# A change to a kernel

A Trainium2 kernel in raw Bass for eight cores. Each change is traced through the code before it is run; then its result is given, and at the end why.

## The inputs

From the reference program:

~~~python
D_MODEL = 1024
BATCH = 8
SEQ = 2048
DEPTH = 4
DEC_BATCH = 128
DEC_SEQ = 4
PAST_LEN = 16384
PAGE_SIZE = 128
N_AB = (DEPTH + 1) // 2
N_C = DEPTH // 2
D_POOL = D_MODEL // 2
POOL_WINDOWS = (2, 4, 8, 16)
N_POOL_GROUPS = len(POOL_WINDOWS)
POOL_GROUP = D_POOL // N_POOL_GROUPS
POOL_HIST = max(POOL_WINDOWS) - 1
D_GMLP = D_MODEL // 2
GMLP_CHUNK = 128
H_GMLP = 4
GMLP_HEAD = D_GMLP // H_GMLP
D_IN_AB = D_POOL + 2 * D_GMLP
D_MIX_AB = D_POOL + D_GMLP
D_CONV = D_MODEL
CONV_WIDTH = 31
CONV_HIST = CONV_WIDTH - 1
D_FF = 4 * D_MODEL
EPS = 1e-6
kernel_name = 'pool_gmlp_conformer_hybrid_step'
def setup_inputs(seed: int = 0) -> dict:
    key = jax.random.key(seed)
    ks = jax.random.split(key, 24)
    f32 = jnp.float32
    def nrm(k, shape, s):
        return s * jax.random.normal(k, shape, f32)
    return {
        'x_prompt': nrm(ks[0], (BATCH, SEQ, D_MODEL), 1.0),
        'x_sample': nrm(ks[1], (DEC_BATCH, DEC_SEQ, D_MODEL), 1.0),
        'state_pool': nrm(ks[2], (N_AB, DEC_BATCH, POOL_HIST, D_POOL), 1.0),
        'state_conv': nrm(ks[3], (N_C, DEC_BATCH, CONV_HIST, D_CONV), 0.5),
        'norm_mix': 1.0 + nrm(ks[4], (DEPTH, D_MODEL), 0.02),
        'norm_ffn': 1.0 + nrm(ks[5], (DEPTH, D_MODEL), 0.02),
        'norm_final': 1.0 + nrm(ks[6], (D_MODEL,), 0.02),
        'ab_w_in': nrm(ks[7], (N_AB, D_MODEL, D_IN_AB), D_MODEL ** -0.5),
        'ab_pool_w': nrm(ks[8], (N_AB, N_POOL_GROUPS, POOL_GROUP, POOL_GROUP), POOL_GROUP ** -0.5),
        'ab_pool_scale': 1.0 + nrm(ks[9], (N_AB, D_POOL), 0.02),
        'ab_ln_g': 1.0 + nrm(ks[10], (N_AB, D_GMLP), 0.02),
        'ab_ln_b': nrm(ks[11], (N_AB, D_GMLP), 0.02),
        'ab_ws': nrm(ks[12], (N_AB, H_GMLP, GMLP_CHUNK, GMLP_CHUNK), GMLP_CHUNK ** -0.5),
        'ab_bs': 1.0 + nrm(ks[13], (N_AB, H_GMLP, GMLP_CHUNK), 0.02),
        'ab_w_out': nrm(ks[14], (N_AB, D_MIX_AB, D_MODEL), D_MIX_AB ** -0.5),
        'c_w_pw1': nrm(ks[15], (N_C, D_MODEL, 2 * D_CONV), D_MODEL ** -0.5),
        'c_w_dw': nrm(ks[16], (N_C, CONV_WIDTH, D_CONV), CONV_WIDTH ** -0.5),
        'c_b_dw': nrm(ks[17], (N_C, D_CONV), 0.02),
        'c_ln_g': 1.0 + nrm(ks[18], (N_C, D_CONV), 0.02),
        'c_ln_b': nrm(ks[19], (N_C, D_CONV), 0.02),
        'c_w_pw2': nrm(ks[20], (N_C, D_CONV, D_MODEL), D_CONV ** -0.5),
        'ffn_w1': nrm(ks[21], (DEPTH, D_MODEL, D_FF), D_MODEL ** -0.5),
        'ffn_w2': nrm(ks[22], (DEPTH, D_FF, D_MODEL), D_FF ** -0.5),
    }
~~~

## The kernel

This version passes the check below. Parts that the changes do not touch are left out, as marked.

~~~python
import numpy as np
import concourse.bass as bass
import concourse.mybir as mybir
from concourse.bass_utils import run_bass_kernel_spmd
F32 = mybir.dt.float32
BF16 = mybir.dt.bfloat16
U8 = mybir.dt.uint8
AF = mybir.ActivationFunctionType
ALU = mybir.AluOpType
NCORES = 8
D = 1024
SEQ = 2048
NS = 64
NSEQ = 16
NTOK = SEQ + NS
DEPTH = 4
EPS = 1e-6
CW = 31
PAGE = 8192
NB = 64
# ... lines 21 to 27 stand in the diff
PC_NFIN = 64
PC_PSCALE = 72
PC_BDW = 80
PC_CLG = 208
# ... lines 32 to 41 left out
    def up(self, key, by=1):
        self.n += by
        self.points[key] = self.n
        return self.sem, by
    def at(self, key):
        return self.sem, self.points.get(key, 0) if self.points.get("counting") else self.points[key]
# ... lines 48 to 51 left out
    def wait_ge(self, sem, val):
        if val > self.seen.get(sem.name, 0):
            self.seen[sem.name] = val
            self.e.wait_ge(sem, val)
# ... lines 56 to 60 left out
    def take(self, key, freed, b=None):
# ... lines 62 to 64 left out
        before = self.freed.get(b)
# ... lines 66 to 72 left out
def write_program(tables):
# ... lines 74 to 98 left out
    w_pw2_d = din("c_w_pw2", [2, D, D])
# ... lines 100 to 109 left out
    PE, ACT, DVE, POOL, SP = (Engine(e) for e in (nc.tensor, nc.scalar, nc.vector, nc.gpsimd, nc.sync))
    def signal(name):
        return Signal(nc, name, tables.setdefault(name, {"counting": True}))
    d_const, d_blk = signal("d_const"), signal("d_blk")
    d_x = [signal("d_x%d" % i) for i in range(6)]
    d_abp, d_ws, d_hist, d_st, d_gv, d_old = (signal(n) for n in ("d_abp", "d_ws", "d_hist", "d_st", "d_gv", "d_old"))
    d_lnbc = signal("d_lnbc")
    d_w = [[signal("d_w%d_%d" % (s, j)) for j in range(2)] for s in range(4)]
    d_hc, d_shs, d_gl, d_pw2, d_sos = (signal(n) for n in ("d_hc", "d_shs", "d_gl", "d_pw2", "d_sos"))
    d_wP = [signal("d_wP%d" % j) for j in range(2)]
    d_sh = [[signal("d_sh%d_%d" % (c, j)) for j in range(2)] for c in range(8)]
    d_ev = [signal("d_ev%d" % j) for j in range(NEV)]
    d_y = signal("d_y")
    ssum = signal("ssum")
    hacc, oacc = signal("hacc"), signal("oacc")
    vacc, aacc, uacc, macc, gacc, pacc, rsum = (signal(n) for n in ("vacc", "aacc", "uacc", "macc", "gacc", "pacc", "rsum"))
    sacc, cacc, conv, lsum, csum = (signal(n) for n in ("sacc", "cacc", "conv", "lsum", "csum"))
    squared, logged, rooted = signal("squared"), signal("logged"), signal("rooted")
    relued, vgelu, acopied, ugelu, vlog, vroot, pmixed = (
# ... lines 129 to 134 stand in the diff
    halo, summed, zeroed = signal("halo"), signal("summed"), signal("zeroed")
    def sb(name, shape, dt=F32):
        return nc.alloc_sbuf_tensor(name, list(shape), dt)
    X = sb("X", [128, 8, NTOK])
    A = sb("A", [128, 8 * NTOK], BF16)
    Av = A[:].rearrange("p (c t) -> p c t", t=NTOK)
    ring = sb("ring", [128, 4, PAGE], BF16)
    pcols = sb("pcols_sb", [128, PC_N])
# ... lines 143 to 151 stand in the diff
    def wview(off, shape, dt):
        n = int(np.prod(shape)) * (4 if dt == F32 else 2)
        assert off % 4 == 0 and off + n <= WORKB, (off, n)
        ap = work[:, off:off + n].bitcast(dt)
        if len(shape) == 2:
            return ap.rearrange("p (a b) -> p a b", b=shape[1])
        if len(shape) == 3:
            return ap.rearrange("p (a b c) -> p a b c", b=shape[1], c=shape[2])
        return ap
    def rview(s, off, k, n):
        return ring[:, s, off:off + k * n].rearrange("p (k n) -> p k n", n=n)
    def pc(col):
        return pcols[:, col:col + 1]
    hids = [wview(20480 + 8192 * j, [8, 512], BF16) for j in range(2)]
    rbs = [wview(36864 + 2048 * j, [512], F32) for j in range(2)]
    Cst = wview(0, [4, 128], F32)
    wmT, wmTs = wview(2048, [4, 128], BF16), wview(3072, [4, 64], BF16)[0:64]
    invcnt = wview(3584, [4, 16], F32)
    zb = wview(3840, [4, 512], BF16)
    maskT, bdmask = wview(3840, [128], F32), wview(4352, [64], F32)[0:64]
    u_s, tmp_s = wview(5888, [4, NS], F32), wview(6912, [4, NS], F32)
    a_ext, as_ext = wview(7936, [4, 15 + 512], F32), wview(7936, [4, NSEQ, 19], F32)
    a_cmp = wview(16368, [4, NS], F32)
    vf = wview(17392, [4, 512], F32)
    lng_bc, lnb_bc = vf[:, 1, :], vf[:, 2, :]
    pbufs = [wview(25584 + 2108 * j, [527], F32) for j in range(2)]
    tmp = wview(29800, [512], F32)
    u = wview(31848, [4, 512], F32)
# ... lines 180 to 198 stand in the diff
    stage = ring[:, 2:4, :].rearrange("p a (c q s) -> p (a c) q s", q=8, s=SEQ // 8)
    Dv = ring[:].rearrange("p a n -> p (a n)").bitcast(F32).rearrange("p (c q s) -> p c q s", q=8, s=SEQ // 8)
    VA, U, OUT = 1, 2, 3
    PW1 = (0, 1)
# ... lines 203 to 208 left out
    def ps_mean(t):
        return 4 + 2 * (t % 2)
# ... lines 211 to 249 left out
    def x_ready(key, half=1):
# ... lines 251 to 258 left out
    def oct_(ap):
        return ap.rearrange("p (s q) -> p q s", q=8)
    def by8(ap):
        return ap.rearrange("p (q s) -> p q s", q=8)
    def smp(ap):
        return ap.rearrange("p (c t) -> p c t", t=NS)
    def cv(c, t):
        return Dv[:, c, :, 64 * t:64 * t + 64]
    def conv_landed(eng, l, blk):
        for j in range(NEV):
            eng.wait_ge(*d_ev[j].at((l, max(b for b in range(blk + 1) if b % NEV == j))))
    def last_x(l, t):
        return ("o", l - 1, 3, t, 7)
    def sp_program():
# ... lines 273 to 275 left out
        SP.e.dma_start(out=pcols[:], in_=pcols_d).then_inc(*d_const.up("pcols", 16))
# ... lines 277 to 299 left out
            SP.wait_ge(*d_st.at((l, "s")))
        for l in (1, 3):
            SP.wait_ge(*d_gl.at((l, "p")))
        SP.wait_ge(*d_old.at(3))
    def sp_ab_params(l):
        i = l // 2
        if l > 0:
            SP.wait_ge(*csum.at(("p", l - 1, 3, 7)))
        for dst, src in ((Cst, bs_d[i].partition_broadcast(128)), (maskT, maskT_d), (bdmask, bdmask_d),
                         (invcnt, invcnt_d)):
            SP.e.dma_start(out=dst, in_=src).then_inc(*d_abp.up(l, 16))
    def sp_ab(l):
        i = l // 2
        SP.e.dma_start(out=nps_old[i], in_=sp_tm[i, :, 4:15, :]).then_inc(*d_old.up(l, 16))
        SP.wait_ge(*vnorm.at((l, 3, 3)))
        SP.e.dma_start(out=lng_bc, in_=lng_d[i].partition_broadcast(128)).then_inc(*d_lnbc.up(l, 16))
        SP.e.dma_start(out=lnb_bc, in_=lnb_d[i].partition_broadcast(128)).then_inc(*d_lnbc.up(l, 16))
# ... lines 317 to 327 left out
        SP.e.dma_start(out=nps_new[i].rearrange("(c p) t -> p c t", p=128), in_=a_cmp).then_inc(*d_st.up((l, "s"), 16))
        SP.wait_ge(*vnorm.at((l, 4, "gv")))
        SP.e.dma_start(out=gv[i], in_=vf[:NS, 0, :]).then_inc(*d_gv.up(l, 16))
    def sp_c(l):
        i = l // 2
        SP.e.dma_start(out=ncs_old[i], in_=sc_tm[i, :, 4:30, :]).then_inc(*d_old.up(l, 16))
        SP.wait_ge(*glu.at((l, 4, 7)))
        SP.e.dma_start(out=ncs_new[i], in_=gl).then_inc(*d_gl.up((l, "s"), 16))
        SP.wait_ge(*stgs.at(l))
        SP.wait_ge(*zeroed.at((l, "new")))
        with nc.allow_non_contiguous_dma(reason="16 new columns"):
            for q in range(4):
                for ii in range(8):
                    SP.e.dma_start(out=gsP[q:128:8, ii:NB:8, 4, :],
                                   in_=stg_s[16 * ii:16 * ii + 16, :, q, :]).then_inc(*d_shs.up(l, 16))
        for c in range(8):
            shuffle_in(SP, 0, l, c, 0, NSH)
        SP.wait_ge(*glu.at((l, "new", 7)))
        with nc.allow_non_contiguous_dma(reason="small state rows"):
            SP.e.dma_start(out=ncp[i], in_=gl[:, :, 0:32]).then_inc(*d_gl.up((l, "p"), 16))
        for blk in range(NB):
# ... lines 349 to 356 left out
            SP.e.dma_start(out=Dv[16 * ii:16 * ii + 16, c, :, :], in_=evs[blk % NEV]).then_inc(*d_ev[blk % NEV].up((l, blk), 16))
# ... lines 358 to 363 left out
    def load(page, j, key, dst, src):
        POOL.e.dma_start(out=dst, in_=src).then_inc(*d_w[page][j].up(key, 16))
# ... lines 366 to 386 left out
    def pool_program():
# ... lines 388 to 394 left out
        POOL.e.dma_start(out=blk8[:], in_=blk8_d.rearrange("p (c r) -> p c r", r=8)).then_inc(*d_blk.up("blk", 16))
        for l in range(DEPTH):
            (pool_ab if l % 2 == 0 else pool_c)(l)
            if l % 2 == 0:
# ... lines 399 to 403 left out
                POOL.wait_ge(*pacc.at(("p", l, 4, 7)))
                load_w2(l, 1)
            else:
                POOL.wait_ge(*silued.at((l, 3, 3)))
                load_w1(l, 0)
                POOL.wait_ge(*silued.at((l, 3, 5)))
                load_w2(l, 0)
                POOL.wait_ge(*silued.at((l, 3, 7)))
# ... lines 412 to 415 left out
            for q in (2, 3):
                POOL.wait_ge(*hacc.at((l, q - 2, 4, 7)))
                load_w1(l, q)
                POOL.wait_ge(*oacc.at(("o", l, q - 2, 4, 7)))
                load_w2(l, q)
            if l + 1 < DEPTH:
# ... lines 422 to 427 left out
                POOL.wait_ge(*oacc.at(("o", l, 2, 4, 7)))
                if l % 2 == 0:
                    load_pw1(l + 1, 1)
                else:
                    load_u(l + 1)
                    POOL.wait_ge(*hacc.at((l, 3, 4, 7)))
                    load_out(l + 1)
                    POOL.wait_ge(*oacc.at(("o", l, 3, 4, 7)))
                    load_w1(l + 1, 0)
    def pool_ws(l):
        i = l // 2
        if l > 0:
            POOL.wait_ge(*csum.at(("p", l - 1, 3, 7)))
        POOL.e.dma_start(out=wmT, in_=wsT_d[i].rearrange("h s t -> s h t")).then_inc(*d_ws.up(l, 16))
        POOL.e.dma_start(out=wmTs, in_=wsTs_d[i].rearrange("h s t -> s h t")).then_inc(*d_ws.up(l, 16))
    def pool_ab(l):
        if l > 0:
            POOL.wait_ge(*csum.at(("p", l - 1, 3, 7)))
        POOL.e.memset(a_ext[:, :, 0:15], 0.0).then_inc(*halo.up((l, 0)))
        for T in range(5):
            if T < 4:
                POOL.wait_ge(*halo.at((l, T)))
            else:
                POOL.wait_ge(*d_hist.at(l))
            for g in range(4):
# ... lines 453 to 459 left out
                else:
                    cur, L = as_ext[:, g], 19
                    fin, *bufs = [b[:, 0:NSEQ * 19].rearrange("p (s l) -> p s l", l=19)
# ... lines 463 to 478 left out
    def shuffle_in(eng, j, l, c, i0, i1):
        eng.wait_ge(*glu.at((l, 3, c)))
# ... lines 481 to 483 left out
    def load_wP(l, c):
        POOL.e.dma_start(out=wPs[c % 2], in_=wP_d[l // 2, :, 8 * c:8 * c + 8, :]).then_inc(*d_wP[c % 2].up((l, c), 16))
    def pool_c(l):
        i = l // 2
        POOL.wait_ge(*oacc.at(("o", l - 1, 3, 4, 7)))
        POOL.wait_ge(*hid.at((l - 1, 3, 4, 7)))
        POOL.wait_ge(*d_gv.at(l - 1))
        POOL.e.memset(gsP[:, :, 4, :], 0.0).then_inc(*zeroed.up((l, "new")))
        POOL.e.memset(gluP[:, :, 0:HALO], 0.0).then_inc(*zeroed.up((l, "halo")))
        POOL.e.dma_start(out=gsP[:, :, 0:4, :], in_=scP[i]).then_inc(*d_hc.up(l, 16))
        load_wP(l, 0)
        load_wP(l, 1)
# ... lines 496 to 505 stand in the diff
        pe_norm(("a", 0, 0))
        for l in range(DEPTH):
            (pe_ab if l % 2 == 0 else pe_c)(l)
            pe_ffn(l)
    def pe_take(key, sig, point, b=None):
        b, before = banks.take(key, (sig, point), b)
        if before:
            PE.wait_ge(*before[0].at(before[1]))
        return b
    def pe_norm(key):
        n = TILES[key[2]].n
        b = pe_take(("n",) + key, logged, key)
        PE.wait_ge(*added.at(key))
        PE.e.matmul(psum[:, b, :n], lhsT=ones_b[:], rhs=norm_dst(key)[:, 0, :], start=True, stop=True).then_inc(*ssum.up(key))
    def mm8(out, lhs, rhs):
        for k in range(8):
            ins = PE.e.matmul(out, lhsT=lhs(k), rhs=rhs(k), start=(k == 0), stop=(k == 7), skip_group_check=True)
        return ins
    def pe_project(acc, key, w, ti):
        t = TILES[ti]
        for o in range(8):
            if ti < 4 or o == 0:
                b = pe_take(key + (o if ti < 4 else 7,), xnew, key + (o if ti < 4 else 7,))
            cols = psum[:, b, :] if ti < 4 else smp(psum[:, b, :])[:, o, :]
            ins = mm8(cols, lambda k: w[:, k, o * 128:(o + 1) * 128], lambda k: Av[:, k, t.x0:t.x0 + t.n])
            if ti < 4 or o == 7:
                ins.then_inc(*acc.up(key + (o,)))
    def pe_ffn(l):
        def hidden(q, ti):
            t, p, key = TILES[ti], w1_page(l, q), ffn_norm(l, q, ti)
            w1 = rview(p, 0, 8, 1024)
            for j in range(8):
# ... lines 538 to 548 left out
                ins = mm8(cols, lambda k: w1[:, k, j * 128:(j + 1) * 128], lambda k: Av[:, k, t.x0:t.x0 + t.n])
                if ti < 4 or j == 7:
                    ins.then_inc(*hacc.up((l, q, ti, j)))
        def outer(q, ti, key=None):
# ... lines 553 to 557 left out
            for o in range(8):
# ... lines 559 to 564 left out
                ins = mm8(cols, lambda k: w2[:, k, o * 128:(o + 1) * 128], lambda k: hb[:, k, :t.n])
                if ti < 4 or o == 7:
                    ins.then_inc(*oacc.up(point))
# ... lines 568 to 580 left out
    def pe_ab_gate(l, T):
        PE.wait_ge(*vnorm.at((l, T, 3 if T < 4 else "z")))
        for hd in range(4):
            if T < 4:
                b = pe_take(("g", l, T, hd), gpart, (l, T, hd))
                for k2 in range(4):
                    ins = PE.e.matmul(psum[:, b, 128 * k2:128 * k2 + 128], lhsT=zb[:, k2, hd * 128:(hd + 1) * 128],
                                      rhs=wmT[:, hd, :], start=(k2 == 0), stop=(k2 == 3), skip_group_check=True)
                ins.then_inc(*gacc.up((l, T, hd)))
# ... lines 590 to 592 left out
            ins = PE.e.matmul(smp(psum[:, b, :])[:, hd, :], lhsT=zb[:NS, 0, hd * 128:(hd + 1) * 128], rhs=wmTs[:, hd, :],
                              start=(hd == 0), stop=(hd == 3), skip_group_check=True)
            if hd == 3:
                ins.then_inc(*gacc.up((l, 4, 3)))
    def pe_ab_mix(l, T):
        t, pw = TILES[T], rview(U, 4096, 4, 128)
        PE.wait_ge(*d_w[U][1].at((l, "u")))
        for g in range(4):
# ... lines 601 to 603 left out
            ins = PE.e.matmul(psum[:, b, :] if T < 4 else smp(psum[:, b, :])[:, g, :], lhsT=pw[:, g, :],
                              rhs=Av[:, g, t.x0:t.x0 + t.n], start=True, stop=True, skip_group_check=True)
            ins.then_inc(*macc.up((l, T, g)))
    def pe_ab(l):
        w_v, w_a, w_u = rview(VA, 0, 8, 512), rview(VA, 4096, 8, 512), rview(U, 0, 8, 512)
        def four(acc, name, freed, T, w, mix=False):
            t = TILES[T]
            for c in range(4):
                if mix and c == 2 and T < 4:
                    pe_ab_mix(l, T - 1)
                if T < 4:
                    b = pe_take((name, l, T, c), freed, (l, T, c))
                elif c == 0:
                    b = pe_take((name, l, 4, 3), freed, (l, "cmp") if freed is acopied else (l, 4, 3))
                cols = psum[:, b, :] if T < 4 else smp(psum[:, b, :])[:, c, :]
                ins = mm8(cols, lambda k: w[:, k, c * 128:(c + 1) * 128], lambda k: Av[:, k, t.x0:t.x0 + t.n])
                if T < 4 or c == 3:
                    ins.then_inc(*acc.up((l, T, c)))
            if mix and T == 4:
                pe_ab_mix(l, 3)
        def proj(ti, key=None):
# ... lines 625 to 630 left out
        for T in range(5):
# ... lines 632 to 656 left out
    def pe_c(l):
        w_c, w_s = rview(PW1[0], 0, 8, D), rview(PW1[1], 0, 8, D)
        for ti in MIXT:
            t, h = TILES[ti], norm_dst(("c", l, ti))
            for c in range(8):
                if ti in C_NORM and c == 5:
                    pe_norm(("c", l, C_NORM[ti]))
                if ti < 4:
                    b1 = pe_take(("c", l, ti, c), glu, (l, ti, c) if ti < 3 else (l, "new", c))
                    b2 = pe_take(("s", l, ti, c), sigm, (l, ti, c))
                elif c == 0:
                    b1 = pe_take(("c", l, 4, 7), glu, (l, 4, 7))
                    b2 = pe_take(("s", l, 4, 7), sigm, (l, 4, 7))
# ... lines 670 to 674 left out
                ins = mm8(o2, lambda k: w_s[:, k, c * 128:(c + 1) * 128], lambda k: h[:, k, :])
                if ti < 4 or c == 7:
                    ins.then_inc(*sacc.up((l, ti, c)))
                ins = mm8(o1, lambda k: w_c[:, k, c * 128:(c + 1) * 128], lambda k: h[:, k, :])
                if ti < 4 or c == 7:
                    ins.then_inc(*cacc.up((l, ti, c)))
# ... lines 681 to 687 stand in the diff
                            skip_group_check=True)
                PE.wait_ge(*convsq.at((l, t, c)))
                PE.e.matmul(psum[:, ps_sq(t), :], lhsT=mean_b[:], rhs=sqb[t % 2], start=(c == 0), stop=(c == 7),
                            skip_group_check=True).then_inc(*lsum.up((l, t, c)))
        PE.wait_ge(*zeroed.at((l, "halo")))
        PE.wait_ge(*d_hc.at(l))
        PE.wait_ge(*d_shs.at(l))
        for blk in range(NB):
            c = blk // 8
            if blk % 8 == 0:
                PE.wait_ge(*d_sh[c][0].at((l, NSH - 1)))
                PE.wait_ge(*d_sh[c][1].at((l, 7)))
            if blk % 2 == 0:
                b = pe_take(("cv", l, blk // 2), convw, (l, blk + 1), blk // 2 % 3)
# ... lines 702 to 708 stand in the diff
            for d in range(ND):
# ... lines 710 to 746 stand in the diff
        act_squares(("a", 0, 0), 0)
        act_squares(("a", 0, 0), 1)
        act_root(("a", 0, 0))
        for l in range(DEPTH):
# ... lines 751 to 762 left out
    def act_log(key):
        n = TILES[key[2]].n
        ACT.wait_ge(*ssum.at(key))
        if key in norm_before:
            ACT.wait_ge(*normed.at(norm_before[key] + (7,)))
        ACT.e.activation(out=norm_rt(key)[:, :n], in_=psum[:, banks.of[("n",) + key], :n], func=AF.Ln, scale=1.0 / D,
                         bias=eps_t[:, 0:1]).then_inc(*logged.up(key))
    def act_exp(key):
        ACT.wait_ge(*logged.at(key))
        ACT.e.activation(out=norm_rt(key), in_=norm_rt(key), func=AF.Exp, scale=-0.5).then_inc(*rooted.up(key))
# ... lines 773 to 777 left out
        for n, (q, ti, j) in enumerate(evictions):
# ... lines 779 to 803 left out
    def act_ab_mix(l, T):
        t = TILES[T]
        for g in range(4):
            ACT.wait_ge(*macc.at((l, T, g)))
            ps = psum[:, banks.of["m", l, T, g], :] if T < 4 else smp(psum[:, banks.of["m", l, 4, 3], :])[:, g, :]
            ACT.e.activation(out=Av[:, g, t.x0:t.x0 + t.n], in_=ps, func=AF.Identity, scale=pc(PC_PSCALE + l // 2 * 4 + g)
                             ).then_inc(*pmixed.up((l, T, g)))
    def act_ab(l):
        ACT.wait_ge(*d_const.at("pcols"))
        def gelu_u(T):
            for c in range(4) if T < 4 else [3]:
# ... lines 815 to 819 left out
                if T < 4:
                    out, ps = u[:, c, :], psum[:, banks.of["u", l, T, c], :]
                else:
                    out, ps = u_s, smp(psum[:, banks.of["u", l, 4, 3], :])[:, 0:4, :]
                ACT.e.activation(out=out, in_=ps, func=AF.Gelu).then_inc(*ugelu.up((l, T, c)))
        for T in range(5):
# ... lines 826 to 837 left out
            if T == 4:
# ... lines 839 to 842 left out
                ps = smp(psum[:, banks.of["a", l, 4, 3], :])[:, 0:4, :]
                ACT.e.activation(out=as_ext[:, :, :, 15:19], in_=ps.rearrange("p c (s j) -> p c s j", j=4), func=AF.Copy
                                 ).then_inc(*acopied.up((l, 4)))
                ACT.e.activation(out=a_cmp, in_=ps, func=AF.Copy).then_inc(*acopied.up((l, "cmp")))
# ... lines 847 to 871 left out
    def act_c(l):
        i = l // 2
        n = 0
        for ti in MIXT:
            for c in range(8) if ti < 4 else [7]:
# ... lines 877 to 884 left out
                if n >= 2:
                    ACT.wait_ge(*glu.at(gates[n - 2]))
                ps, sg = psum[:, banks.of["s", l, ti, c], :], sgs[n % 2]
                ACT.e.activation(out=by8(sg) if ti < 4 else sg, in_=oct_(ps) if ti < 4 else ps, func=AF.Sigmoid
                                 ).then_inc(*sigm.up((l, ti, c)))
                gates = (gates if n else []) + [(l, ti, c) if ti < 3 or ti == 4 else (l, "new", c)]
# ... lines 891 to 893 left out
            if ti == 4:
                ACT.wait_ge(*glu.at((l, 4, 7)))
                ACT.e.activation(out=stg_s, in_=gl.rearrange("p c (s q) -> p c q s", q=4), func=AF.Copy
                                 ).then_inc(*stgs.up(l))
        def squares(c, pair):
            for t in pair:
                if c or t >= 2:
                    ACT.wait_ge(*lsum.at((l, t, c - 1) if c else (l, t - 2, 7)))
                ACT.e.activation(out=by8(sqb[t % 2]), in_=cv(c, t), func=AF.Square).then_inc(*convsq.up((l, t, c)))
        for blk in range(NB):
            ACT.wait_ge(*conv.at((l, blk | 1)))
# ... lines 905 to 915 stand in the diff
        squares(7, (0, 1))
# ... lines 917 to 923 stand in the diff
                ACT.wait_ge(*cstat.at((l, t)))
                ACT.e.activation(out=rs[t % 2], in_=rs[t % 2], func=AF.Ln, bias=eps_t[:, 0:1]).then_inc(*clog.up((l, t)))
            for t in tiles:
# ... lines 927 to 938 stand in the diff
            squares(c, (2, 3))
# ... lines 940 to 967 stand in the diff
    def dve_program():
        DVE.e.memset(ones_b[:], 1.0).then_inc(*ready.up("ones"))
        DVE.e.memset(mean_b[:], 1.0 / D).then_inc(*ready.up("mean"))
        DVE.e.memset(eps_t[:], EPS).then_inc(*ready.up("eps"))
        dve_add_chunks(("a", 0, 0))
# ... lines 973 to 979 left out
    def dve_ws(l):
        DVE.wait_ge(*d_abp.at(l))
        DVE.wait_ge(*d_ws.at(l))
        DVE.e.tensor_tensor(out=wmT, in0=wmT, in1=maskT.unsqueeze(1).to_broadcast([128, 4, 128]), op=ALU.mult
                            ).then_inc(*ready.up(("wmT", l)))
        DVE.e.tensor_tensor(out=wmTs, in0=wmTs, in1=bdmask.unsqueeze(1).to_broadcast([64, 4, 64]), op=ALU.mult
                            ).then_inc(*ready.up(("ws", l)))
    def dve_add_chunks(key):
        sq = norm_dst(key)
        DVE.wait_ge(*squared.at(key + (8,)))
        for w in (4, 2, 1):
            if w < 4:
                DVE.wait_ge(*added.at(key + (2 * w,)))
            DVE.e.tensor_tensor(out=sq[:, 0:w, :], in0=sq[:, 0:w, :], in1=sq[:, w:2 * w, :], op=ALU.add
                                ).then_inc(*added.up(key + (w,) if w > 1 else key))
    def dve_apply(key, c):
# ... lines 996 to 1000 left out
        DVE.e.scalar_tensor_tensor(out=out, in0=x, scalar=pc(norm_gain(key) + c), in1=r, op0=ALU.mult, op1=ALU.mult
                                   ).then_inc(*normed.up(key + (c,)))
    def dve_add(sig, key, ti):
        t, o = TILES[ti], key[-1]
        DVE.wait_ge(*sig.at(key))
        ps = psum[:, banks.of[key], :]
        if ti < 4:
# ... lines 1008 to 1013 stand in the diff
            if q == 0:
                DVE.wait_ge(*xnew.at(("p", l, ti, 7)))
# ... lines 1016 to 1024 stand in the diff
                t, key = TILES[ti], ffn_norm(l, q, ti)
                hb = hids[(5 * q + ti) % 2]
                for j in range(8) if ti < 4 else [7]:
                    DVE.wait_ge(*relued.at((l, q, ti, j)))
                    if q or ti > 1:
                        m = 5 * q + ti - 2
                        DVE.wait_ge(*oacc.at(("o", l, m // 5, m % 5, 7)))
                    DVE.e.tensor_tensor(out=hb[:, j, :] if ti < 4 else hb[:, :, :NS],
                                        in0=psum[:, banks.of["h", l, q, ti, j], :] if ti < 4 else smp(psum[:, banks.of["h", l, q, ti, j], :]),
                                        in1=rbs[n % 2] if ti < 4 else smp(rbs[n % 2]), op=ALU.mult).then_inc(*hid.up((l, q, ti, j)))
# ... lines 1035 to 1059 left out
    def dve_ab_gate(l, T):
        i, t = l // 2, TILES[T]
        for hd in range(4):
            DVE.wait_ge(*gacc.at((l, T, hd if T < 4 else 3)))
            DVE.wait_ge(*ready.at(("cst", l)))
            if T < 4:
                ps, cst, out = psum[:, banks.of["g", l, T, hd], :].rearrange("p (k t) -> p k t", t=128), Cst[:, hd, :], tmp
                cst, out = cst.unsqueeze(1).to_broadcast([128, 4, 128]), tmp.rearrange("p (k t) -> p k t", t=128)
                to, uu = tmp, u[:, hd, :]
            else:
                ps = smp(psum[:, banks.of["g", l, 4, 3], :])[:, hd, :].rearrange("p (s j) -> p s j", j=4)
# ... lines 1071 to 1083 left out
    def dve_ab_pooled(l, T):
        t = TILES[T]
        DVE.wait_ge(*uacc.at((l, T, 3)))
        for g in range(4):
# ... lines 1088 to 1090 left out
            if T == 4:
                fin = fin[:, 0:NSEQ * 19].rearrange("p (s l) -> p s l", l=19)
                DVE.e.scalar_tensor_tensor(out=po.rearrange("p (s j) -> p s j", j=4), in0=fin[:, :, 15:19],
                                           scalar=1.0 / (2 << g), in1=as_ext[:, g, :, 15:19], op0=ALU.mult,
                                           op1=ALU.subtract).then_inc(*pooledr.up((l, T, g)))
                continue
            DVE.e.scalar_tensor_tensor(out=po, in0=fin[:, 15:527], scalar=1.0 / (2 << g), in1=a_ext[:, g, 15:527],
                                       op0=ALU.mult, op1=ALU.subtract
                                       ).then_inc(*pooledr.up((l, T, g, "mean") if T == 0 else (l, T, g)))
            if T == 0:
                DVE.wait_ge(*pooledr.at((l, 0, g, "mean")))
# ... lines 1102 to 1106 left out
    def dve_ab(l):
        i = l // 2
        for T in range(5):
# ... lines 1110 to 1123 left out
            for k2 in range(ns):
                if T:
                    DVE.wait_ge(*gacc.at((l, T - 1, 3)))
                DVE.e.tensor_scalar(out=zb[:m, k2, :], in0=vf[:m, k2, :], scalar1=mv[:m, k2, 0:1], scalar2=vr[:m, k2:k2 + 1],
                                    op0=ALU.subtract, op1=ALU.mult).then_inc(*vnorm.up((l, T, k2) if T < 4 else (l, T, "z")))
            if T == 4:
                DVE.wait_ge(*d_lnbc.at(l))
                DVE.e.scalar_tensor_tensor(out=vf[:m, 0, :], in0=vf[:m, 0, :], scalar=mv[:m, 0, 0:1], in1=lng_bc[:m, :],
                                           op0=ALU.subtract, op1=ALU.mult).then_inc(*vnorm.up((l, 4, "g")))
                DVE.wait_ge(*vnorm.at((l, 4, "g")))
                DVE.e.scalar_tensor_tensor(out=vf[:m, 0, :], in0=vf[:m, 0, :], scalar=vr[:m, 0:1], in1=lnb_bc[:m, :],
                                           op0=ALU.mult, op1=ALU.add).then_inc(*vnorm.up((l, 4, "gv")))
                dve_add_chunks(keys[0])
# ... lines 1137 to 1147 stand in the diff
                DVE.wait_ge(*d_abp.at(l))
                for hd in range(4):
                    DVE.e.scalar_tensor_tensor(out=Cst[:, hd, :], in0=psum[:, banks.of["rs", l], 128 * hd:128 * hd + 128],
                                               scalar=pc(PC_GLB + 4 * i + hd), in1=Cst[:, hd, :], op0=ALU.mult, op1=ALU.add
# ... lines 1152 to 1154 left out
    def dve_c(l):
        i = l // 2
        DVE.wait_ge(*oacc.at(("o", l - 1, 3, 4, 7)))
        n = 0
        for ti in MIXT:
            for c in range(8) if ti < 4 else [7]:
# ... lines 1161 to 1168 left out
                ps, sg = psum[:, banks.of["c", l, ti, c], :], sgs[n % 2]
                n += 1
                if ti == 4:
                    DVE.e.tensor_tensor(out=gl, in0=smp(ps), in1=smp(sg), op=ALU.mult).then_inc(*glu.up((l, 4, c)))
                    continue
                DVE.e.tensor_tensor(out=stage[:, c, :, 64 * ti:64 * ti + 64], in0=oct_(ps), in1=by8(sg), op=ALU.mult
                                    ).then_inc(*glu.up((l, ti, c)))
                if ti == 3:
                    if c == 0:
                        DVE.wait_ge(*d_gl.at((l, "s")))
                        DVE.wait_ge(*stgs.at(l))
# ... lines 1180 to 1191 stand in the diff
            for t in pair:
                if c or t >= 2:
                    DVE.wait_ge(*lsum.at((l, t, c - 1) if c else (l, t - 2, 7)))
# ... lines 1195 to 1200 stand in the diff
                                in1=b.unsqueeze(2).to_broadcast([128, 32, NSEQ]), op=ALU.add
# ... lines 1202 to 1213 stand in the diff
        copies(7, (0, 1))
        def variance(t):
            DVE.wait_ge(*meansq.at((l, t)))
# ... lines 1217 to 1267 stand in the diff
        DVE.e.tensor_tensor(out=rs_s, in0=psum[:, b, NS:2 * NS], in1=rs_s, op=ALU.subtract
                            ).then_inc(*cstat.up((l, "s", "var")))
        DVE.e.tensor_tensor(out=Ds, in0=Ds, in1=psum[:, b, 0:NS].unsqueeze(1).to_broadcast([128, 8, NS]), op=ALU.subtract
                            ).then_inc(*cstat.up((l, "s", "sub")))
        DVE.wait_ge(*croot.at((l, "s")))
# ... lines 1273 to 1285 stand in the diff
    pool_program()
    sp_program()
    for t in tables.values():
        t["counting"] = False
# ... lines 1290 to 1378 left out
~~~

## The check

Each version is built for the chip and then run in the instruction-level simulator with its race detector on. The run must end, and the outputs must be finite and agree with the reference within bounds. A version can fail by a data race, a semaphore race, a deadlock, NaN or inf, wrong values, a read of memory that it has not written, or a refusal by the build. The simulator fills memory that was never written with NaN and refuses most reads of bytes that still belong to an earlier tile.

## Change 1, to the kernel above

~~~diff
--- before.py
+++ after.py
@@ -21,7 +21,7 @@
 ND = 5
 HALO = 4
 GC = HALO + SEQ // 8
-NEV = 5
+NEV = 7
 NSH = 5
 PC_NMIX = 0
 PC_NFFN = 32
@@ -129,6 +129,7 @@
         signal(n) for n in ("relued", "vgelu", "acopied", "ugelu", "vlog", "vroot", "pmixed"))
     sigm, stgs, convw, convsq, meansq, silued, clog, croot = (
         signal(n) for n in ("sigm", "stgs", "convw", "convsq", "meansq", "silued", "clog", "croot"))
+    warmed = signal("warmed")
     ready, added, normed, hid, xnew = (signal(n) for n in ("ready", "added", "normed", "hid", "xnew"))
     vstat, vnorm, pooledr, gpart, gated = (signal(n) for n in ("vstat", "vnorm", "pooledr", "gpart", "gated"))
     glu, built, cvcopy, cstat, cnorm, csamp = (signal(n) for n in ("glu", "built", "cvcopy", "cstat", "cnorm", "csamp"))
@@ -143,9 +144,9 @@
     ones_b = sb("ones_b", [128, 128], BF16)
     mean_b = sb("mean_b", [128, 128], BF16)
     blk8 = sb("blk8_sb", [128, 16, 8], BF16)
-    eps_t = sb("eps_t", [128, 1])
+    eps_t, warm = sb("eps_t", [128, 1]), sb("warm", [128, 1])
     n_rt, s_rt = sb("n_rt", [128, 512]), sb("s_rt", [128, NS])
-    WORKB = 41728
+    WORKB = 40960
     work = sb("work", [128, WORKB], U8)
     psum = nc.alloc_psum_tensor("psum", [128, 8, 512], F32)
     banks = Banks()
@@ -180,19 +181,18 @@
     st6, mv, vr = wview(40040, [4, 6], F32), wview(40136, [4, 2], F32), wview(40168, [4], F32)
     fbufs = [ring[:, 2, 4608 + 1054 * j:5662 + 1054 * j].bitcast(F32) for j in range(3)] + [pbufs[1]]
     hs = [wview(8192 * j, [8, 512], BF16) for j in range(2)]
-    hs_s = wview(26624, [8, NS], BF16)
     pw2 = wview(0, [8, D], BF16)
     gluP = A[:, 0:NB * GC].rearrange("p (b s) -> p b s", s=GC)
     gsP = wview(16384, [NB, ND, NSEQ], BF16)
-    sgs = [wview(27648 + 2048 * j, [512], F32) for j in range(2)]
-    stg_s = wview(31744, [8, 4, NSEQ], BF16)
-    gl = wview(33792, [8, NS], F32)
+    gl, hs_s = wview(26624, [8, NS], F32), wview(28672, [8, NS], BF16)
+    stg_s = wview(29696, [8, 4, NSEQ], BF16)
+    sgs = [wview(30720 + 2048 * j, [512], F32) for j in range(2)]
     csv = wview(26624, [NB, NSEQ], F32)
-    evs = [wview(30720 + 1024 * j, [256], F32) for j in range(NEV)]
-    sqb = [wview(35840 + 1024 * j, [512], BF16) for j in range(2)]
+    evs = [wview(off + 1024 * j, [256], F32) for off, n in ((30720, 3), (12288, 4)) for j in range(n)]
+    sqb = [wview(33792 + 1024 * j, [512], BF16) for j in range(2)]
     cvb = [n_rt[:, 256 * j:256 * j + 256].bitcast(BF16) for j in range(2)]
-    dgs = [wview(37888 + 1280 * j, [ND, 128], BF16) for j in range(2)]
-    wPs = [wview(40448 + 640 * j, [8, ND * 8], BF16) for j in range(2)]
+    dgs = [wview(35840 + 1280 * j, [ND, 128], BF16) for j in range(3)]
+    wPs = [wview(39680 + 640 * j, [8, ND * 8], BF16) for j in range(2)]
     rs = [wview(16384 + 2048 * j, [512], F32) for j in range(2)]
     Ds, rs_s = wview(20480, [8, NS], F32), wview(24576, [NS], F32)
     cvb_s, sqb_s = wview(22528, [8, NS], BF16), wview(23552, [8, NS], BF16)
@@ -496,10 +496,13 @@
         for c in range(8):
             shuffle_in(POOL, 1, l, c, NSH, 8)
         POOL.wait_ge(*cacc.at((l, 3, 7)))
-        POOL.e.dma_start(out=pw2, in_=w_pw2_d[i].rearrange("(kc p) n -> p kc n", p=128)).then_inc(*d_pw2.up(l, 16))
+        pw2_v = w_pw2_d[i].rearrange("(kc p) n -> p kc n", p=128)
+        POOL.e.dma_start(out=pw2[:, 0:6, :], in_=pw2_v[:, 0:6, :]).then_inc(*d_pw2.up((l, 0), 16))
         for c in range(2, 8):
             POOL.wait_ge(*built.at((l, 8 * c - 9)))
             load_wP(l, c)
+        conv_landed(POOL, l, NB - 1)
+        POOL.e.dma_start(out=pw2[:, 6:8, :], in_=pw2_v[:, 6:8, :]).then_inc(*d_pw2.up((l, 1), 16))
     def pe_program():
         PE.wait_ge(*ready.at("ones"))
         PE.wait_ge(*ready.at("mean"))
@@ -681,7 +684,7 @@
         def sums(c, pair):
             for t in pair:
                 if c == 0:
-                    pe_take(("lm", l, t), cnorm, (l, t, 1, "mean"), ps_mean(t))
+                    pe_take(("lm", l, t), cnorm, (l, t, 3, "mean"), ps_mean(t))
                     pe_take(("lq", l, t), cstat, (l, t), ps_sq(t))
                 PE.wait_ge(*cvcopy.at((l, t, c)))
                 PE.e.matmul(psum[:, ps_mean(t), :], lhsT=mean_b[:], rhs=cvb[t % 2], start=(c == 0), stop=(c == 7),
@@ -702,7 +705,7 @@
             if blk % 32 == 0:
                 pe_take(("cs", l, blk // 32), csamp, (l, "in", blk // 32), PSS)
             PE.wait_ge(*built.at((l, blk)))
-            dg = dgs[blk % 2]
+            dg = dgs[blk % 3]
             for d in range(ND):
                 PE.e.matmul(psum[:, b, 256 * (blk % 2):256 * (blk % 2) + 256], lhsT=dg[:, d, :],
                             rhs=gluP[:, blk, HALO - d:GC - d], start=(d == 0), stop=(d == ND - 1), skip_group_check=True)
@@ -710,37 +713,42 @@
                 ins = PE.e.matmul(psum[:, PSS, 16 * (blk % 32):16 * (blk % 32) + 16], lhsT=dg[:, d, :],
                                   rhs=gsP[:, blk, 4 - d, :], start=(d == 0), stop=(d == ND - 1), skip_group_check=True)
             ins.then_inc(*conv.up((l, blk)))
-            if blk % 8 == 5 and c:
-                sums(c - 1, (0, 1))
+            if blk % 8 == 1 and c > 1:
+                sums(c - 2, (0, 1))
+        sums(6, (0, 1))
         sums(7, (0, 1))
-        def group(t, o, b):
-            pe_take(("p", l, t, o), xnew, ("p", l, t, o), b)
-            mm8(psum[:, b, :], lambda k: pw2[:, k, o * 128:(o + 1) * 128],
-                lambda k: Av[:, k, 512 * t:512 * t + 512]).then_inc(*csum.up(("p", l, t, o)))
-        PE.wait_ge(*d_pw2.at(l))
-        PE.wait_ge(*silued.at((l, 0, 7)))
+        def group(t, o, b=None):
+            b = pe_take(("p", l, t, o), xnew, ("p", l, t, o), b)
+            for k in range(8):
+                if o == 0:
+                    PE.wait_ge(*silued.at((l, t, k)))
+                    PE.wait_ge(*d_pw2.at((l, k // 6)))
+                ins = PE.e.matmul(psum[:, b, :], lhsT=pw2[:, k, o * 128:(o + 1) * 128],
+                                  rhs=Av[:, k, 512 * t:512 * t + 512], start=(k == 0), stop=(k == 7), skip_group_check=True)
+            ins.then_inc(*csum.up(("p", l, t, o)))
         for o in range(8):
             group(0, o, o % 4)
             sums(o, (2, 3))
-        PE.wait_ge(*silued.at((l, 1, 7)))
         for o in range(8):
             group(1, o, o % 4)
         banks.n = 0
-        pe_norm(("f", l, 0))
-        b = pe_take(("ls", l), cstat, (l, "s", "sub"))
-        PE.wait_ge(*cvcopy.at((l, "s")))
-        PE.wait_ge(*convsq.at((l, "s")))
-        for x, src in ((0, cvb_s), (1, sqb_s)):
-            for c in range(8):
-                ins = PE.e.matmul(psum[:, b, NS * x:NS * x + NS], lhsT=mean_b[:], rhs=src[:, c, :], start=(c == 0),
-                                  stop=(c == 7), skip_group_check=True)
-        ins.then_inc(*lsum.up((l, "s")))
-        PE.wait_ge(*silued.at((l, 2, 7)))
-        pe_project(csum, ("p", l, 2), pw2, 2)
+        for o in range(8):
+            if o == 4:
+                b = pe_take(("ls", l), cstat, (l, "s", "sub"))
+                PE.wait_ge(*cvcopy.at((l, "s")))
+                PE.wait_ge(*convsq.at((l, "s")))
+                for x, src in ((0, cvb_s), (1, sqb_s)):
+                    for c in range(8):
+                        ins = PE.e.matmul(psum[:, b, NS * x:NS * x + NS], lhsT=mean_b[:], rhs=src[:, c, :], start=(c == 0),
+                                          stop=(c == 7), skip_group_check=True)
+                ins.then_inc(*lsum.up((l, "s")))
+            if o == 7:
+                pe_norm(("f", l, 0))
+            group(2, o)
+        for o in range(8):
+            group(3, o)
         PE.wait_ge(*silued.at((l, 4, 7)))
         pe_project(csum, ("p", l, 4), pw2, 4)
-        PE.wait_ge(*silued.at((l, 3, 7)))
-        pe_project(csum, ("p", l, 3), pw2, 3)
         pe_norm(("f", l, 1))
     def act_program():
         ACT.wait_ge(*ready.at("eps"))
@@ -905,11 +913,10 @@
             if blk >= NEV:
                 ACT.wait_ge(*d_ev[blk % NEV].at((l, blk - NEV)))
             else:
-                ACT.wait_ge(*d_gl.at((l, "p")))
-                ACT.wait_ge(*d_shs.at(l))
+                ACT.wait_ge(*glu.at((l, "new", 7)))
             ACT.e.activation(out=evs[blk % NEV], in_=psum[:, banks.of["cv", l, blk // 2], 256 * (blk % 2):256 * (blk % 2) + 256],
                              func=AF.Identity, bias=pc(PC_BDW + i * NB + blk)).then_inc(*convw.up((l, blk)))
-            if blk % 8 == 3 and blk > 8:
+            if blk % 8 == 7 and blk > 8:
                 conv_landed(ACT, l, blk // 8 * 8 - 1)
                 squares(blk // 8 - 1, (0, 1))
         conv_landed(ACT, l, NB - 1)
@@ -917,7 +924,7 @@
         def mean_square(t):
             ACT.wait_ge(*lsum.at((l, t, 7)))
             if t >= 2:
-                ACT.wait_ge(*cnorm.at((l, t - 2, 1)))
+                ACT.wait_ge(*cnorm.at((l, t - 2, 3)))
             ACT.e.activation(out=rs[t % 2], in_=psum[:, ps_mean(t), :], func=AF.Square).then_inc(*meansq.up((l, t)))
         def roots(tiles):
             for t in tiles:
@@ -927,12 +934,19 @@
                 ACT.wait_ge(*clog.at((l, t)))
                 ACT.e.activation(out=rs[t % 2], in_=rs[t % 2], func=AF.Exp, scale=-0.5).then_inc(*croot.up((l, t)))
         def silu(t, c):
-            ACT.wait_ge(*cnorm.at((l, t, c // 4)))
-            ACT.e.activation(out=oct_(Av[:, c, 512 * t:512 * t + 512]), in_=cv(c, t), func=AF.Silu,
+            ACT.wait_ge(*cnorm.at((l, t, c // 2)))
+            ACT.e.activation(out=by8(Av[:, c, 512 * t:512 * t + 512]), in_=cv(c, t), func=AF.Silu,
                              scale=pc(PC_CLG + 8 * i + c), bias=pc(PC_CLB + 8 * i + c)).then_inc(*silued.up((l, t, c)))
+        def preload(func, key):
+            if len(key) > 1:
+                ACT.wait_ge(*warmed.at(key[1]))
+            ACT.e.activation(out=warm[:], in_=eps_t[:], func=func).then_inc(*warmed.up(key[0]))
+        preload(AF.Ln, [(l, "ln")] + ([(l - 2, "silu")] if l > 1 else []))
         mean_square(0)
+        roots((0,))
         mean_square(1)
-        roots((0, 1))
+        roots((1,))
+        preload(AF.Silu, [(l, "silu"), (l, "ln")])
         for c in range(8):
             silu(0, c)
         for c in range(8):
@@ -940,28 +954,27 @@
             silu(1, c)
         mean_square(2)
         mean_square(3)
+        roots((2, 3))
+        for c in range(8):
+            silu(2, c)
         ACT.wait_ge(*d_sos.at(l))
         ACT.e.activation(out=sqb_s, in_=Ds, func=AF.Square).then_inc(*convsq.up((l, "s")))
         act_squares(("f", l, 0), 0)
         act_squares(("f", l, 0), 1)
-        roots((2, 3))
-        for c in range(8):
-            silu(2, c)
         for c in range(8):
             silu(3, c)
         ACT.wait_ge(*lsum.at((l, "s")))
         b = banks.of["ls", l]
         ACT.e.activation(out=rs_s, in_=psum[:, b, 0:NS], func=AF.Square).then_inc(*meansq.up((l, "s")))
-        act_log(("f", l, 0))
         ACT.wait_ge(*cstat.at((l, "s", "var")))
         ACT.e.activation(out=rs_s, in_=rs_s, func=AF.Ln, bias=eps_t[:, 0:1]).then_inc(*clog.up((l, "s")))
-        act_exp(("f", l, 0))
+        act_log(("f", l, 0))
         ACT.wait_ge(*clog.at((l, "s")))
         ACT.e.activation(out=rs_s, in_=rs_s, func=AF.Exp, scale=-0.5).then_inc(*croot.up((l, "s")))
+        act_exp(("f", l, 0))
         for c in range(8):
             ACT.wait_ge(*cnorm.at((l, "s")))
-            ACT.e.activation(out=Av[:, c, SEQ:NTOK].rearrange("p (s q) -> p q s", q=4),
-                             in_=Ds[:, c, :].rearrange("p (q s) -> p q s", q=4), func=AF.Silu,
+            ACT.e.activation(out=Av[:, c, SEQ:NTOK], in_=Ds[:, c, :], func=AF.Silu,
                              scale=pc(PC_CLG + 8 * i + c), bias=pc(PC_CLB + 8 * i + c)).then_inc(*silued.up((l, 4, c)))
         act_squares(("f", l, 1), 0)
         act_squares(("f", l, 1), 1)
@@ -1008,6 +1021,10 @@
             x = X[:, o, t.x0:t.x0 + t.n]
         else:
             x, ps = X[:, :, t.x0:t.x0 + t.n], smp(ps)
+        if sig is csum:
+            q = 8 if ti < 4 else 4
+            x = x.rearrange("p (s q) -> p s q", q=q) if ti < 4 else x.rearrange("p c (s q) -> p c s q", q=q)
+            ps = ps.rearrange("p (q s) -> p s q", q=q) if ti < 4 else ps.rearrange("p c (q s) -> p c s q", q=q)
         DVE.e.tensor_tensor(out=x, in0=ps, in1=x, op=ALU.add).then_inc(*xnew.up(key))
     def dve_ffn(l):
         def outer(q, ti, key=None):
@@ -1016,9 +1033,9 @@
             else:
                 DVE.wait_ge(*xnew.at(("o", l, q - 1, ti, 7)))
             for o in range(8) if ti < 4 else [7]:
-                dve_add(oacc, ("o", l, q, ti, o), ti)
                 if key:
                     dve_apply(key, o)
+                dve_add(oacc, ("o", l, q, ti, o), ti)
         n = 0
         for q in range(4):
             for ti in range(5):
@@ -1137,11 +1154,11 @@
             if T and l:
                 DVE.wait_ge(*xnew.at(last_x(l, T - 1)))
             for o in range(8):
-                if T:
-                    dve_add(pacc, ("p", l, T - 1, o), T - 1)
                 if T < 4:
                     for key in keys:
                         dve_apply(key, o)
+                if T:
+                    dve_add(pacc, ("p", l, T - 1, o), T - 1)
             dve_ab_pooled(l, T)
             if T == 0:
                 DVE.wait_ge(*rsum.at(l))
@@ -1180,12 +1197,12 @@
                     DVE.e.tensor_tensor(out=by8(gl[:, c, 0:32]), in0=oct_(ps)[:, :, 60:64], in1=by8(sg)[:, :, 60:64],
                                         op=ALU.mult).then_inc(*glu.up((l, "new", c)))
         def build(blk):
-            if blk >= 2:
-                DVE.wait_ge(*conv.at((l, blk - 2)))
+            if blk >= 3:
+                DVE.wait_ge(*conv.at((l, blk - 3)))
             c = blk // 8
             DVE.wait_ge(*d_wP[c % 2].at((l, c)))
             w = wPs[c % 2][:, blk % 8, :].rearrange("p (d r) -> p d r", r=8)
-            DVE.e.tensor_tensor(out=dgs[blk % 2].rearrange("p d (c r) -> p d c r", r=8),
+            DVE.e.tensor_tensor(out=dgs[blk % 3].rearrange("p d (c r) -> p d c r", r=8),
                                 in0=blk8[:].unsqueeze(1).to_broadcast([128, ND, 16, 8]),
                                 in1=w.unsqueeze(2).to_broadcast([128, ND, 16, 8]), op=ALU.mult).then_inc(*built.up((l, blk)))
         def copies(c, pair):
@@ -1195,6 +1212,8 @@
                 DVE.e.tensor_copy(by8(cvb[t % 2]), cv(c, t)).then_inc(*cvcopy.up((l, t, c)))
         def sample_in(half):
             DVE.wait_ge(*conv.at((l, 32 * half + 31)))
+            DVE.wait_ge(*d_gl.at((l, "p")))
+            DVE.wait_ge(*d_shs.at(l))
             b = pcols[:, PC_BDW + i * NB + 32 * half:PC_BDW + i * NB + 32 * half + 32]
             DVE.e.tensor_tensor(out=csv[:, 32 * half:32 * half + 32, :],
                                 in0=psum[:, PSS, :].rearrange("p (b s) -> p b s", s=NSEQ),
@@ -1202,12 +1221,13 @@
                                 ).then_inc(*csamp.up((l, "in", half)))
         DVE.wait_ge(*d_blk.at("blk"))
         build(0)
+        build(1)
         for blk in range(NB):
-            if blk + 1 < NB:
-                build(blk + 1)
+            if blk + 2 < NB:
+                build(blk + 2)
             if blk == 32:
                 sample_in(0)
-            if blk % 8 == 3 and blk > 8:
+            if blk % 8 == 7 and blk > 8:
                 conv_landed(DVE, l, blk // 8 * 8 - 1)
                 copies(blk // 8 - 1, (0, 1))
         conv_landed(DVE, l, NB - 1)
@@ -1217,51 +1237,56 @@
             DVE.wait_ge(*lsum.at((l, t, 7)))
             DVE.e.tensor_tensor(out=rs[t % 2], in0=psum[:, ps_sq(t), :], in1=rs[t % 2], op=ALU.subtract
                                 ).then_inc(*cstat.up((l, t)))
-        def four(g, t):
-            return Dv[:, 4 * g:4 * g + 4, :, 64 * t:64 * t + 64]
+        def two(g, t):
+            return Dv[:, 2 * g:2 * g + 2, :, 64 * t:64 * t + 64]
         def minus_mean(t, g):
-            DVE.e.tensor_tensor(out=four(g, t), in0=four(g, t),
-                                in1=by8(psum[:, ps_mean(t), :]).unsqueeze(1).to_broadcast([128, 4, 8, 64]), op=ALU.subtract
+            DVE.e.tensor_tensor(out=two(g, t), in0=two(g, t),
+                                in1=by8(psum[:, ps_mean(t), :]).unsqueeze(1).to_broadcast([128, 2, 8, 64]), op=ALU.subtract
                                 ).then_inc(*cnorm.up((l, t, g, "mean")))
         def times_root(t, g):
             DVE.wait_ge(*croot.at((l, t)))
             DVE.wait_ge(*cnorm.at((l, t, g, "mean")))
-            DVE.e.tensor_tensor(out=four(g, t), in0=four(g, t),
-                                in1=by8(rs[t % 2]).unsqueeze(1).to_broadcast([128, 4, 8, 64]), op=ALU.mult
+            DVE.e.tensor_tensor(out=two(g, t), in0=two(g, t),
+                                in1=by8(rs[t % 2]).unsqueeze(1).to_broadcast([128, 2, 8, 64]), op=ALU.mult
                                 ).then_inc(*cnorm.up((l, t, g)))
         def add(t, o):
             dve_add(csum, ("p", l, t, o), t)
+        DVE.wait_ge(*lsum.at((l, 0, 7)))
+        minus_mean(0, 0)
         variance(0)
-        variance(1)
-        minus_mean(0, 0)
         minus_mean(0, 1)
         times_root(0, 0)
+        minus_mean(0, 2)
         times_root(0, 1)
+        minus_mean(0, 3)
+        times_root(0, 2)
+        times_root(0, 3)
+        variance(1)
         sample_in(1)
-        minus_mean(1, 0)
-        minus_mean(1, 1)
-        times_root(1, 0)
-        times_root(1, 1)
+        for g in range(4):
+            minus_mean(1, g)
+        for g in range(4):
+            times_root(1, g)
         for o in range(8):
             copies(o, (2, 3))
             add(0, o)
         variance(2)
         variance(3)
-        for g in range(2):
+        for g in range(4):
             minus_mean(2, g)
-            add(1, 2 * g)
-            add(1, 2 * g + 1)
+            add(1, g)
+        for g in range(4):
+            times_root(2, g)
+            add(1, g + 4)
         DVE.wait_ge(*d_sos.at(l))
         DVE.e.tensor_copy(cvb_s, Ds).then_inc(*cvcopy.up((l, "s")))
-        for g in range(2):
-            times_root(2, g)
-            add(1, 2 * g + 4)
-            add(1, 2 * g + 5)
+        for g in range(4):
+            minus_mean(3, g)
+        for g in range(4):
+            times_root(3, g)
         dve_add_chunks(("f", l, 0))
-        for g in range(2):
-            minus_mean(3, g)
-        for g in range(2):
-            times_root(3, g)
+        for o in range(8):
+            add(2, o)
         b = banks.of["ls", l]
         DVE.wait_ge(*meansq.at((l, "s")))
         DVE.wait_ge(*lsum.at((l, "s")))
@@ -1273,13 +1298,11 @@
         DVE.wait_ge(*cstat.at((l, "s", "sub")))
         DVE.e.tensor_tensor(out=Ds, in0=Ds, in1=rs_s.unsqueeze(1).to_broadcast([128, 8, NS]), op=ALU.mult
                             ).then_inc(*cnorm.up((l, "s")))
+        dve_add_chunks(("f", l, 1))
         for o in range(8):
-            add(2, o)
             dve_apply(("f", l, 0), o)
-        dve_add_chunks(("f", l, 1))
+            add(3, o)
         add(4, 7)
-        for o in range(8):
-            add(3, o)
     pe_program()
     act_program()
     dve_program()
~~~

### Trace

1. The diff in order.
 - NEV goes from 5 to 7, with matching `d_ev` signals.
 - New `warmed` signal and `warm` tile. WORKB 41728 becomes 40960.
 - Work offsets move for `gl`, `hs_s`, `stg_s`, `sgs`, `evs`, `sqb`, `dgs` (now three) and `wPs`.
 - pool_c: `pw2` loads in two parts on `d_pw2`.
 - pe_c: `sums` come later, `dgs[blk % 3]`, per-k waits, tile order 0, 1, 2, 3, 4 on `csum`, `ls` and `pe_norm` move.
 - act_c: eviction waits change, `squares` move, preloads, SiLU layout, order of roots and squares.
 - dve_add: permuted views for `csum`. dve_ffn and dve_ab: apply before add.
 - dve_c: build distance 3, quarter steps `two`, mean subtracted before variance, tail reordered.

2. Space. `wPs` ends at 39680 + 1280 = 40960 = WORKB. `dgs` covers 35840 to 39680, `sqb` 33792 to 35840, `rbs` ends at 40960, and `vr` at 40184. All fit, and every start is a multiple of 4. SBUF use falls by 768 bytes a partition and rises by 4 for `warm`.

3. Do the moved views collide? `evs[0..2]` cover 30720 to 33792, over `sgs` (30720 to 34816). The eviction waits `glu.at((l, "new", 7))`, which DVE issues last of the gates, so the `sgs` readers are done. `csv` (26624 to 30720) covers `gl`, `hs_s` and `stg_s`. `sample_in` now waits `d_gl` "p" and `d_shs` itself, which carries over the waits dropped from ACT. `evs[3..6]` at 12288 to 16384 lie in `hs[1]` and in pw2 chunks 6 and 7. Their first write waits `conv`, later on PE than the projections, and the skill's TensorE page states that matmuls complete in program order. Chunks 6 and 7 load after `conv_landed(POOL, l, NB - 1)`. Closed.

4. Does `conv_landed` still name landed blocks with NEV = 7? For blk 7 the maxima are block 7 for j = 0 and blocks 1 to 6 for the others. For blk 63, 63 % 7 = 0, so j = 0 takes 63 and j = 1 takes 57. Slot reuse waits `d_ev` of blk - 7. Each slot has its own semaphore.

5. `dgs`, three deep. build(0) and build(1) run first, and build(2) at blk 0. build(3) rewrites slot 0 after `conv(l, 0)`, and build(63) after conv 60. `built(63)` is reached at blk 61. `load_wP(l, 2)` waits built 8*2-9 = 7, the last reader of slot 0. This holds.

6. Can the delayed `sums` stall? At blk 15 DVE does copies(0) after build(17), which needs only conv(14). PE does sums(0) at blk 17, after conv(15), which releases ACT's eviction 15 and squares(0). The last trips are sums(5) at blk 57, then 6 and 7 after the loop; copies(6) at DVE's blk 63 needs lsum of c = 5, already issued. No cycle.

7. Preloads. For l = 1, `preload(AF.Ln, [(l, "ln")])` waits nothing; the SiLU one waits "ln"; for l = 3 the first waits `(1, "silu")`. `warm` is never read elsewhere, and `eps_t` is ready. Closed.

8. Layout. SiLU now writes Av in Dv's order, q outer. The group output columns are (q s), and dve_add reads PSUM as `"p (q s) -> p s q"` against X as `"p (s q)"`, q = 8. For samples q = 4 on both sides. Every element meets its own token.

9. Are two PSUM readers ordered? Before, `variance(0)`, which waits `meansq(0)`, stood ahead of `minus_mean(0, 0)`. Now:
 `DVE.wait_ge(*lsum.at((l, 0, 7)))`, then `minus_mean(0, 0)`
 reads `psum[:, ps_mean(0), :]`, bank 4, all partitions. ACT's `mean_square(0)` also waits only `lsum (l, 0, 7)` and reads bank 4. Nothing puts either ahead of the other. The Trainium skill's PSUM page says ScalarE and VectorE reading one bank and quadrant together raise `PSUM_COLLISION`, reads against reads included. The step that supplied the order was moved behind. On t = 1, 2 and 3 `variance(t)` still comes first, so only t = 0 is exposed, in layers 1 and 3. That is a finding.

10. Who frees pw2 for the next layer? pe_c formerly ran tile 4, then tile 3, so `csum ("p", l, 3, 7)` came last. Now `group(3, o)` ends, then
 `pe_project(csum, ("p", l, 4), pw2, 4)`
 reads all of pw2 (0 to 16384) afterwards, having waited `silued (l, 4, 7)`. In `sp_ab_params(2)` the guard is still `SP.wait_ge(*csum.at(("p", l - 1, 3, 7)))`, that is, tile 3 of layer 1. It then writes `Cst` at 0 to 2048 (pw2 chunk 0), and `invcnt`, `maskT` and `bdmask` at 3584 to 4608 (chunks 1 and 2). The count for tile 3 is reached before tile 4's nine-chunk wait resolves, so no printed line orders these DMAs after the tile 4 matmuls.

11. Correction to step 10: tile 4 has eight k chunks per output, not nine; the overlap is unchanged. Could SP be held by something else? Where `sp_ab_params(2)` is called is in the left-out lines; its own printed wait is the one meant to protect these bytes, and it no longer covers the last reader. POOL's writer with the same guard in `pool_ab` comes behind FFN waits such as `hacc (l, q - 2, 4, 7)` in its queue, which may protect it; `pool_ws`'s call site is left out.

12. Tail for a cycle. PE takes banks 0 to 3 for group(2, 0..3) and 4 for `ls`, groups 4 to 6 on 5 to 7, `pe_norm` on 0 after xnew of (2, 0). DVE reaches add(2, 0) after `dve_add_chunks(("f", l, 0))`, which needs ACT's squares only, ahead of silu(3). `ls` frees through DVE's "sub" after add(2, 7). Bank 6 needs minus_mean(3, 3), ahead of add(2) on DVE. No loop appears.

13. FFN and AB swaps of apply and add touch separate tiles as far as the key shows; the calls that choose `key` are partly left out.

14. Weighing. Space, layout and waits hold. Two unordered pairs remain. The bank 4 reads by ACT and DVE in layer 1 come first in time, on every run where both wake on the same `lsum`. The parameter DMAs into pw2 against tile 4's matmuls follow, a plain write against read. Both are accesses that nothing printed orders, so a data race is the forecast.

Verdict before the run: it fails with a data race (chance of passing: 6 in 100).

### Result

The version failed with a data race.

~~~text
PsumBankConflict: PSUM bank conflict (core 0): DVE READ(psum) and the earlier Activation READ(psum) both use PSUM bank 4, partitions 0-31, and nothing orders them: the earlier instruction is Activation instruction #387 and engine DVE is only synchronized with Activation instructions through #384.
Prior Instruction I-18590 : ACT Activation out=[dt.float32@work_set+4096:[[10240, 128], [1, 512]]] in=[dt.float32@psum_set+2048:[[4096, 128], [1, 512]], 0, 1, 0] func=ActivationFunctionType.Square  update:S[meansq]++1
Current Instruction I-22214 : DVE TensorTensor out=[dt.float32@ring_set:[[16384, 128], [256, 16], [1, 64]]] in=[dt.float32@ring_set:[[16384, 128], [256, 16], [1, 64]], dt.float32@psum_set+2048:[[4096, 128], [0, 2], [1, 512]]] op=AluOpType.subtract  update:S[cnorm]++1
~~~

## Trying a fix

Step 9 found it: Activation #387 is `mean_square(0)`'s Square, the DVE subtract is `minus_mean(0, 0)`, and both read PSUM bank 4. DVE needs `meansq` first. Step 10's stale tile 3 guards on `pw2` bytes are mended too.

~~~diff
--- before.py
+++ after.py
@@ -305,5 +305,5 @@
         i = l // 2
         if l > 0:
-            SP.wait_ge(*csum.at(("p", l - 1, 3, 7)))
+            SP.wait_ge(*csum.at(("p", l - 1, 4, 7)))
         for dst, src in ((Cst, bs_d[i].partition_broadcast(128)), (maskT, maskT_d), (bdmask, bdmask_d),
                          (invcnt, invcnt_d)):
@@ -438,10 +438,10 @@
         i = l // 2
         if l > 0:
-            POOL.wait_ge(*csum.at(("p", l - 1, 3, 7)))
+            POOL.wait_ge(*csum.at(("p", l - 1, 4, 7)))
         POOL.e.dma_start(out=wmT, in_=wsT_d[i].rearrange("h s t -> s h t")).then_inc(*d_ws.up(l, 16))
         POOL.e.dma_start(out=wmTs, in_=wsTs_d[i].rearrange("h s t -> s h t")).then_inc(*d_ws.up(l, 16))
     def pool_ab(l):
         if l > 0:
-            POOL.wait_ge(*csum.at(("p", l - 1, 3, 7)))
+            POOL.wait_ge(*csum.at(("p", l - 1, 4, 7)))
         POOL.e.memset(a_ext[:, :, 0:15], 0.0).then_inc(*halo.up((l, 0)))
         for T in range(5):
@@ -1253,4 +1253,5 @@
             dve_add(csum, ("p", l, t, o), t)
         DVE.wait_ge(*lsum.at((l, 0, 7)))
+        DVE.wait_ge(*meansq.at((l, 0)))
         minus_mean(0, 0)
         variance(0)
~~~

`meansq` (l, 0) rises when ACT's bank 4 read completes and depends on nothing later in DVE's queue, so the pair is ordered without a cycle. The tile 4 `csum` count comes last from PE; tile 3 already stands behind the `ls` matmuls and `d_sos`, so the later guards should add no loop. The remaining risk is a race in left-out lines, chiefly around the moved buffers or reordered norms. Chance of passing: 77 in 100.

The patched version passed the check.

The run confirms that the patched version passes; it was not run on a chip. The added `meansq` wait cures the fault and gives up the overlap of the two bank 4 reads. The `lsum` wait before it is now redundant. The three guards moved to tile 4 were not tested alone, and the one in `pool_ab` repeats an order that POOL's `hacc` waits already give.

## Why change 1 failed

Two engines may not access one PSUM bank and quadrant at once, reads against reads included. The rule comes from the message and from the Trainium skill's PSUM page, which agree. Before the change `variance(0)` stood ahead of every `minus_mean`, so its wait on `meansq` ordered the two reads.

On a chip, reads that overlapped would do harm: the page measures a ScalarE read with a VectorE read as raising `PSUM_COLLISION` and mostly returning wrong data.

The trace in hindsight. The forecast of a data race was right, and step 9 decided it. Step 6 holds: `sums(c - 2, ...)` at `blk % 8 == 1`, `c > 1` gives sums(0) at 17, behind conv(17) and so behind conv(15). The "nine-chunk wait" of step 10 is false, and step 11 corrects it to eight.

Steps 10 and 11 raise a possible second fault: the guards on `csum.at(("p", l - 1, 3, 7))` end before tile 4's reads of `pw2`. No message shows it, and whether it could fail turns on the left-out call sites of `sp_ab_params` and `pool_ws`. `pool_ab` is covered in any case, since POOL first waits for `hacc` counts of layer l - 1, which PE issues after tile 4. The patched version moves all three guards to tile 4, so its pass does not show whether the old ones would have raced. Step 13 also rested on left-out calls.

To carry over. When a wait on another engine is moved behind a PSUM access, check that something still orders the two engines on that bank, even if both only read; when the last tile in a loop order changes, check every guard that named the old last tile.
